# A change to a kernel

A Trainium2 kernel in Tile. Each change is traced through the code before it is run; then its result is given, and at the end why.

## The inputs

From the reference program:

~~~python
D_MODEL = 1024
BATCH = 1
SEQ = 1024
DEPTH = 2
DEC_BATCH = 1
DEC_SEQ = 32
PAST_LEN = 512
CHUNK = 64
Q_BLOCK = 128
N_MIXERS = 2
N_SSD = (DEPTH + 1) // 2
N_SB = DEPTH // 2
SSD_EXPAND = 2
D_INNER = SSD_EXPAND * D_MODEL
SSD_HEADDIM = 64
SSD_HEADS = D_INNER // SSD_HEADDIM
SSD_GROUPS = 8
SSD_HPG = SSD_HEADS // SSD_GROUPS
SSD_STATE = 128
SSD_CONV = 4
CONV_DIM = D_INNER + 2 * SSD_GROUPS * SSD_STATE
D_IN_PROJ = 2 * D_INNER + 2 * SSD_GROUPS * SSD_STATE + SSD_HEADS
SB_HEADS = 16
SB_HEADDIM = D_MODEL // SB_HEADS
SB_SCALE = 1.0 / math.sqrt(SB_HEADDIM)
D_FF = 4 * D_MODEL
EPS = 1e-6
kernel_name = 'hybrid_ssd_stickbreaking_stream_step'
_first_inputs = setup_inputs
_narrow_inputs = setup_inputs
~~~

The reference program's inputs, by name, type and shape:

~~~text
x_prompt: float32 [1, 1024, 1024]
x_sample: float32 [1, 32, 1024]
state_ssm: float32 [1, 1, 32, 64, 128]
state_conv: float32 [1, 1, 3, 4096]
cache_k: float32 [1, 1, 512, 16, 64]
cache_v: float32 [1, 1, 512, 16, 64]
norm_mix: float32 [2, 1024]
norm_mlp: float32 [2, 1024]
ssd_in_w: float32 [1, 1024, 6176]
ssd_conv_w: float32 [1, 4, 4096]
ssd_conv_b: float32 [1, 4096]
ssd_dt_bias: float32 [1, 32]
ssd_a_log: float32 [1, 32]
ssd_d: float32 [1, 32]
ssd_norm_w: float32 [1, 2048]
ssd_out_w: float32 [1, 2048, 1024]
sb_qkv_w: float32 [1, 1024, 3072]
sb_q_gain: float32 [1, 64]
sb_k_gain: float32 [1, 64]
sb_out_w: float32 [1, 1024, 1024]
mlp_up: float32 [2, 1024, 4096]
mlp_down: float32 [2, 4096, 1024]
~~~

## The kernel

This version passes the check below. Parts that the changes do not touch are left out, as marked.

~~~python
from contextlib import ExitStack
import concourse.bass as bass
import concourse.tile as tile
from concourse import mybir
from concourse._compat import with_exitstack
F32 = mybir.dt.float32
F32R = mybir.dt.float32r
BF16 = mybir.dt.bfloat16
AF = mybir.ActivationFunctionType
ALU = mybir.AluOpType
PSUM = bass.MemoryType.PSUM
D = 1024
SEQ = 1024
DEC = 32
T = SEQ + DEC
KD = D // 128
NG = 3
GW = T // NG
GRP = [slice(g * GW, (g + 1) * GW) for g in range(NG)]
# ... lines 20 to 25 left out
C_NMIX = 512
C_NMLP = C_NMIX + 16
# ... lines 28 to 33 left out
C_NW = C_DS + 16
C_QG = C_NW + 16
C_KG = C_QG + 1
C_HALF = C_KG + 1
NC_COLS = C_HALF + 4
def weave(main, side, lead=0):
    n, m = len(main), len(side)
    j = 0
    for i, f in enumerate(main):
        f()
        want = max(i + 1 - lead, 0) * m // (n - lead)
        while j < want:
            side[j]()
            j += 1
    while j < m:
        side[j]()
        j += 1
def late(make, n):
    box = []
    def go(i):
        if i == 0:
            box.extend(make())
            assert len(box) == n, len(box)
        box[i]()
    return [lambda i=i: go(i) for i in range(n)]
@with_exitstack
def hybrid_step(ctx: ExitStack, tc: tile.TileContext, xt, cst, cbf, w_in, w_out, w_up0, w_dn0, w_qkv, w_o,
                w_up1, w_dn1, ssm0, ck, cv, y_o, pssm_o, sssm_o, conv_o, pk_o, v_o):
    nc = tc.nc
    ve, sc, gp, te = nc.vector, nc.scalar, nc.gpsimd, nc.tensor
    dma = nc.sync.dma_start
    cp = ctx.enter_context(tc.tile_pool(name="cp", bufs=1))
    ap = ctx.enter_context(tc.tile_pool(name="ap", bufs=1))
    wp = ctx.enter_context(tc.tile_pool(name="wp", bufs=1))
    hx = ctx.enter_context(tc.tile_pool(name="hx", bufs=1))
    dp = ctx.enter_context(tc.tile_pool(name="dp", bufs=1, space=bass.MemoryType.DRAM))
    cs = cp.tile([128, NC_COLS], F32, name="cs", tag="cs")
    cb16 = cp.tile([128, 320], BF16, name="cb16", tag="cb16")
    ident = cs[:, C_ID:C_ID + 128]
    ones = cs[:, C_ONES:C_ONES + 128]
    blk = cs[:, C_BLK:C_BLK + 128]
    def col(c, n=1):
        return cs[:, c:c + n]
    rstd = ap.tile([128, T], F32, name="rstd", tag="rstd")
    xg = {}
    rota = {"ws": [0, 1], "wh": [0, 1, 2], "wl": [0, 1, 2]}
    def wtile(kind, dt, name):
        n = rota[kind].pop(0)
        rota[kind].append(n)
        return wp.tile([128, 1024], dt, name=f"{kind}_{name}", tag=f"{kind}{n}")
    def load_w(src, name):
        if isinstance(src, bass.AP):
            st = wtile("ws", F32, name)
            dma(st, src)
        else:
            st = src
        hi = wtile("wh", F32R, name)
        lo = wtile("wl", F32R, name)
        sc.activation(hi, st, AF.Copy)
        ve.tensor_tensor(lo, st, hi.bitcast(F32), op=ALU.subtract)
        return hi, lo
    def gemm(src, xs, pp, evac, name, f0=0, w=None, tag="g", gmajor=False, mid=None, step=4):
        box = {}
        nk = len(xs)
        def start():
            box["w"] = w() if callable(w) else load_w(src, name)
            box["ps"] = [pp.tile([128, 512], F32, name=f"ps_{name}_{g}", tag=tag) for g in range(NG)]
        def kstep(k):
            if k == 0:
                start()
            wh, wl = box["w"]
            xh, xl = xs[k]
            c = k * (1024 // nk) + f0
            for i, (a, b) in enumerate(((wh, xh), (wh, xl), (wl, xh))):
                for g in range(NG):
                    te.matmul(box["ps"][g][:, :GW], a[:, c:c + 128], b[:, GRP[g]],
                              start=(k == 0 and i == 0), stop=(k == nk - 1 and i == 2))
            if k == nk - 1:
                if mid:
                    mid()
                for g in range(NG):
                    evac(g, box["ps"][g][:, :GW])
        def gstep(g, k0):
            if k0 == 0:
                if g == 0:
                    box["w"] = w() if callable(w) else load_w(src, name)
                box["ps"] = pp.tile([128, 512], F32, name=f"ps_{name}_{g}", tag=tag)
            wh, wl = box["w"]
            for k in range(k0, min(k0 + step, nk)):
                xh, xl = xs[k]
                c = k * (1024 // nk) + f0
                for i, (a, b) in enumerate(((wh, xh), (wh, xl), (wl, xh))):
                    te.matmul(box["ps"][:, :GW], a[:, c:c + 128], b[:, GRP[g]],
                              start=(k == 0 and i == 0), stop=(k == nk - 1 and i == 2))
            if k0 + step >= nk:
                evac(g, box["ps"][:, :GW])
        if gmajor:
            return [lambda g=g, k=k: gstep(g, k) for g in range(NG) for k in range(0, nk, step)]
        return [lambda k=k: kstep(k) for k in range(nk)]
    def run(thunks):
        for f in thunks:
            f()
    def xsplit(d, x, gain, name):
        h = ap.tile([128, T], F32R, name=f"xh_{name}", tag=f"xh{d}")
        l = ap.tile([128, T], F32R, name=f"xl_{name}", tag=f"xl{d}")
        if gain is None:
            sc.activation(h, x, AF.Copy)
            ve.tensor_tensor(l, x, h.bitcast(F32), op=ALU.subtract)
        else:
            sc.activation(h, x, AF.Copy, scale=gain)
            ve.scalar_tensor_tensor(l, x, gain, h.bitcast(F32), op0=ALU.mult, op1=ALU.subtract)
        xg[d] = (h, l)
    def newton(pss, n, out, m):
        for g, ps in enumerate(pss):
            ve.tensor_scalar(m[:, GRP[g]], ps[:, :GW], 1.0 / n, EPS, op0=ALU.mult, op1=ALU.add)
        rsqrt((m, out))
    def rsqrt(*pairs):
        for m, out in pairs:
            sc.activation(out, m, AF.Ln)
        for m, out in pairs:
            sc.activation(out, out, AF.Exp, scale=-0.5)
        for m, out in pairs:
            ve.scalar_tensor_tensor(m, m, -0.5, out, op0=ALU.mult, op1=ALU.mult)
            ve.tensor_tensor(m, m, out, op=ALU.mult)
            ve.scalar_tensor_tensor(out, m, 1.5, out, op0=ALU.add, op1=ALU.mult)
    def colsum(pp, tag, lhs, x, name):
        out = []
        for g in range(NG):
            ps = pp.tile([128, 512], F32, name=f"ss_{name}{g}", tag=tag)
            te.matmul(ps[:, :GW], lhs, x[:, GRP[g]], start=True, stop=True)
            out.append(ps)
        return out
    class Norm:
# ... lines 167 to 169 left out
        def scratch(self, name):
            return self.tp.tile([128, T], F32, name=f"{name}_{self.name}", tag=self.tag, bufs=self.bufs)
        def add(self, d, x, sq=None, add=None):
            xsplit(d, x, col(self.gain + d), f"{self.name}{d}")
# ... lines 174 to 178 left out
            else:
                sc.activation(s, x, AF.Square)
            if self.n:
                (add or (ve if self.n == KD - 1 else gp)).tensor_tensor(self.acc, self.acc, s, op=ALU.add)
            self.n += 1
        def finish(self, pp, tag="g"):
            newton(colsum(pp, tag, ones, self.acc, self.name), D, rstd, self.acc)
    def ssd_layer():
# ... lines 187 to 189 left out
        st = ExitStack()
        with st:
            sp = st.enter_context(tc.tile_pool(name="sp", bufs=1))
            qp = st.enter_context(tc.tile_pool(name="qp", bufs=2))
            first = ExitStack()
            pg = first.enter_context(tc.tile_pool(name="p0", bufs=6, space=PSUM))
            p1 = first.enter_context(tc.tile_pool(name="p1", bufs=2, space=PSUM))
# ... lines 197 to 200 left out
            w48 = load_w(w_in[48], "i48")
            nm = Norm(C_NMIX, qp, "n0", tag="cv")
            for d in range(KD):
                x = hx.tile([128, T], F32, name=f"x0_{d}", tag=f"h{d}")
                dma(x, xt[d])
                if d == 0:
                    dma(cs, cst)
                nm.add(d, x, gp if d % 2 else sc, ve)
            dma(cb16, cbf)
            SW = 288
# ... lines 211 to 214 left out
            def P32(n):
                return qp.tile([128, SW], F32, name=n, tag=n, bufs=1)
            v, dt, u, s, s2, q, acs, rs = (P32(n) for n in ("dtv", "dt", "dtu", "dts", "dts2", "dtq", "acs", "rs"))
            ve.memset(v[:, 256:SW], 0.0)
            def dt_evac(g, ps):
                t0, t1 = g * GW, (g + 1) * GW
                for sg in range(5):
                    lo, hi = max(256 * sg, t0), min(256 * sg + 256, t1, T)
                    if lo < hi:
                        p0, c0 = (32 * sg, lo - 256 * sg) if sg < 4 else (0, lo - 768)
                        ve.tensor_tensor(v[p0:p0 + 32, c0:c0 + hi - lo], ps[96:128, lo - t0:hi - t0],
                                         rstd[96:128, lo:hi], op=ALU.mult)
            def dt_chain():
                na = qp.tile([128, 1], F32, name="na", tag="na", bufs=1)
                sc.activation(na, col(C_AL), AF.Exp)
                sc.activation(v, v, AF.Identity, bias=col(C_DTB))
                sc.activation(u, v, AF.Abs)
                sc.activation(u, u, AF.Exp, scale=-1.0)
                ve.tensor_scalar(s, u, 2.0, None, op0=ALU.add)
                ve.reciprocal(s, s)
                ve.tensor_tensor(s, s, u, op=ALU.mult)
                sc.activation(s2, s, AF.Square)
                ve.tensor_scalar(q, s2, 2.0 / 17, 2.0 / 15, op0=ALU.mult, op1=ALU.add)
                for c in (13, 11, 9, 7, 5, 3, 1):
                    ve.tensor_tensor(q, q, s2, op=ALU.mult)
                    ve.tensor_scalar(q, q, 2.0 / c, None, op0=ALU.add)
                ve.tensor_tensor(q, q, s, op=ALU.mult)
                ve.scalar_tensor_tensor(dt, v, 0.0, q, op0=ALU.max, op1=ALU.add)
                ve.tensor_scalar(u, dt, na[:, 0:1], -1.0, op0=ALU.mult, op1=ALU.mult)
                gp.memset(rs, 1.0)
                for c in range(3):
                    gp.memset(rs[:, 128 * c:128 * c + 1], 0.0)
# ... lines 247 to 277 left out
            def conv_tile(g, kind):
# ... lines 279 to 283 left out
                def evac(gi, ps):
# ... lines 285 to 309 left out
            def z_tile(g, j):
                fi = 6 * g + 4 + j
                box = {}
                def slot():
                    if g == 7:
                        return hx.tile([128, T], F32, name=f"z_{g}{j}", tag=f"h{j}")
                    return qp.tile([128, T], F32, name=f"z_{g}{j}", tag=f"z{j}", bufs=1)
                def evac(gi, ps):
# ... lines 318 to 321 left out
                    if gi == NG - 1:
                        t = qp.tile([128, T + 6], F32, name=f"zt_{g}{j}", tag="cv", bufs=2)
                        sc.activation(t[:, :T], z, AF.Tanh)
                        ve.scalar_tensor_tensor(z, t[:, :T], 1.0, z, op0=ALU.add, op1=ALU.mult)
                        slots[g, f"z{j}"] = z
                return gemm(w_in[fi], [xg[k] for k in range(KD)], pg, evac, f"i{fi}", gmajor=True)
            def scan_thunks(g):
                out = []
                box = {}
                def stage_a(c):
                    w = 128 if c < 8 else 32
                    tk = slice(128 * c, 128 * c + w)
                    B, C, x0, x1 = (slots[g, k] for k in ("B", "C", "x0", "x1"))
                    ab = qp.tile([128, 4, 128], F32, name=f"ab_{g}_{c}", tag="ab", bufs=3)
                    dma(ab[:, :, :w], acs_d[4 * g:4 * g + 4, tk].partition_broadcast(128))
                    A = pa.tile([128, 512], F32, name=f"pa_{g}_{c}", tag="pa", bufs=2)
# ... lines 338 to 341 left out
                    cbm = qp.tile([128, 128], F32, name=f"cbm_{g}_{c}", tag="cbm")
                    ve.tensor_tensor(cbm[0:w, :w], A[0:w, 0:w], cs[0:w, C_MASK:C_MASK + w], op=ALU.mult)
                    L = qp.tile([128, 4, 128], F32, name=f"L_{g}_{c}", tag="L")
                    for h in range(4):
                        ve.tensor_scalar(L[0:w, h, :w], ab[0:w, h, :w], naT[0:w, c, 4 * g + h:4 * g + h + 1], 0.0,
                                         op0=ALU.add, op1=ALU.min)
                    sc.activation(L[0:w, :, :w], L[0:w, :, :w], AF.Exp)
                    ve.tensor_tensor(L[0:w, :, :w], L[0:w, :, :w], cbm[0:w, None, :w].to_broadcast([w, 4, w]), op=ALU.mult)
                    xd = qp.tile([128, 2, 256], F32, name=f"xd_{g}_{c}", tag="xd")
                    xv = A[0:w, 128:384].rearrange("p (h d) -> p h d", d=64)
                    for i, src in enumerate((dtT, ddT)):
                        ve.tensor_tensor(xd[0:w, i, :].rearrange("p (h d) -> p h d", d=64), xv,
                                         src[0:w, c, 4 * g:4 * g + 4, None].to_broadcast([w, 4, 64]), op=ALU.mult)
                    bt = qp.tile([128, 128], F32, name=f"bt_{g}_{c}", tag="bt")
                    sc.activation(bt[0:w, :], A[0:w, 384:512], AF.Copy)
# ... lines 357 to 361 left out
                def stage_b(c):
                    w = 128 if c < 8 else 32
                    tk = slice(128 * c, 128 * c + w)
                    L, xd, bt, ce = box.pop(c)
                    if c == 8:
                        h = qp.tile([128, 256], F32, name=f"h0_{g}", tag="hst", bufs=3)
                        dma(h, ssm0[g])
# ... lines 369 to 372 left out
                    Bp = pa.tile([128, 512], F32, name=f"pb_{g}_{c}", tag="pb", bufs=2)
                    te.matmul(Bp[:, 256:512], bt[0:w, :], xd[0:w, 1, :], start=True, stop=True)
                    for hd in range(4):
                        o = Bp[64 * (hd % 2):64 * (hd % 2) + 64, 128 * (hd // 2):128 * (hd // 2) + w]
                        te.matmul(o, xd[0:w, 0, 64 * hd:64 * hd + 64], L[0:w, hd, :w], start=True, stop=(h is None))
                        if h is not None:
                            te.matmul(o, h[:, 64 * hd:64 * hd + 64], ce[:, hd, :w], start=False, stop=True)
                    hn = qp.tile([128, 256], F32, name=f"h_{g}_{c}", tag="hst", bufs=3)
                    if h is None:
                        ve.tensor_copy(hn, Bp[:, 256:512])
                    else:
                        ht = qp.tile([128, 256], F32, name=f"ht_{g}_{c}", tag="ht", bufs=1)
                        gp.tensor_tensor(ht.rearrange("p (h d) -> p h d", d=64), h.rearrange("p (h d) -> p h d", d=64),
                                         een[:, 4 * g:4 * g + 4, c, None].to_broadcast([128, 4, 64]), op=ALU.mult)
                        ve.tensor_tensor(hn, ht, Bp[:, 256:512], op=ALU.add)
                    for j in range(2):
                        x = slots[g, f"x{j}"]
                        ve.scalar_tensor_tensor(x[:, tk], x[:, tk], col(C_DS + 2 * g + j), Bp[:, 128 * j:128 * j + w],
                                                op0=ALU.mult, op1=ALU.add)
                    box["h"] = hn
                    if c == 7:
                        dma(pssm_o[g], hn)
                    if c == 8:
                        dma(sssm_o[g], hn)
                for c in range(9):
                    out.append(lambda c=c: stage_a(c))
                    if c > 0:
                        out.append(lambda c=c: stage_b(c - 1))
                out.append(lambda: stage_b(8))
                return out
            def gate(g):
                ys = [slots[g, f"x{j}"] for j in range(2)]
                box = {}
                def scratch(n):
                    return qp.tile([128, T + 6], F32, name=f"{n}_{g}", tag="cv", bufs=2)[:, :T]
                def a():
                    box["s"] = [scratch(f"gs{j}") for j in range(2)]
                    for j in range(2):
                        gp.tensor_tensor(ys[j], ys[j], slots[g, f"z{j}"], op=ALU.mult)
                        sc.activation(box["s"][j], ys[j], AF.Square)
                    gp.tensor_tensor(box["s"][0], box["s"][0], box["s"][1], op=ALU.add)
                def b():
                    newton(colsum(pa, "pb", ones, box["s"][0], f"g{g}"), 256, box["s"][1], box["s"][0])
                def c():
                    for j in range(2):
                        ve.scalar_tensor_tensor(ys[j], ys[j], col(C_NW + 2 * g + j), box["s"][1],
                                                op0=ALU.mult, op1=ALU.mult)
                        dma(yn_d[2 * g + j], ys[j])
                return [a, b, c]
            run(gemm(None, [xg[k] for k in range(KD)], pg, dt_evac, "dt", w=lambda: w48, mid=lambda: nm.finish(p1)))
            run(conv_tile(0, "B"))
            run(conv_tile(0, "C"))
            dt_chain()
            run(conv_tile(0, "x0"))
            run(conv_tile(0, "x1"))
            dt_tokens()
            first.close()
            pg = st.enter_context(tc.tile_pool(name="pg", bufs=4, space=PSUM, reuse_waits="tile"))
            pa = st.enter_context(tc.tile_pool(name="pa", bufs=2, space=PSUM, reuse_waits="tile"))
# ... lines 432 to 443 left out
            dma(conv_o, cvo)
            gt = gate(7)
            gt[0]()
            X = load_x(xt, (2, 3, 4, 5, 0, 1, 6, 7))
            main = []
            for b in range(2):
                main += late(lambda b=b: down_block(w_out[b], load_o(yn_d, b, sp, lambda i: f"pre{i % 2}", 1), X, pg,
                                                    f"o{b}", gmajor=True), 24)
            run(main[:5] + gt[1:2] + main[5:10] + gt[2:] + main[10:])
        return yn_d, X
    def mlp_pools(st, stp, name):
        mp = st.enter_context(tc.tile_pool(name=f"mp{name}", bufs=2, reuse_waits="tile"))
        pp = stp.enter_context(tc.tile_pool(name=f"pp{name}", bufs=8, space=PSUM, reuse_waits="tile"))
        return mp, pp
    def accum(X, d, name, scaled=None, add=None):
        def f(g, ps):
            if scaled:
                v = scaled.tile([128, GW], F32, name=f"sx_{name}{d}{g}", tag="v", bufs=3)
                ve.tensor_tensor(v, ps, rstd[:, GRP[g]], op=ALU.mult)
                add.tensor_tensor(X[d][:, GRP[g]], X[d][:, GRP[g]], v, op=ALU.add)
# ... lines 464 to 475 stand in the diff
                d = 2 * dpair + j
                out += gemm(None, xs, pp, accum(X, d, name, scaled, add), f"{name}_{d}", f0=128 * j,
                            w=lambda dpair=dpair, j=j: weights(dpair, j), gmajor=gmajor, step=step)
                if done:
                    out.append(lambda d=d: done(d))
        return out
    def mlp(X, nm, w_up, w_dn, mp, pp, name, done):
        mids = {}
        def up(f):
            def evac(g, ps):
                if g == 0:
                    mids[f] = (mp.tile([128, T], F32R, name=f"mh_{name}{f}", tag="mh", bufs=6),
                               mp.tile([128, T], F32R, name=f"ml_{name}{f}", tag="ml", bufs=6))
                h, l = mids[f]
                v = mp.tile([128, GW], F32, name=f"v_{name}{f}{g}", tag="v", bufs=3)
                sc.activation(v, ps, AF.Relu)
                sc.activation(h[:, GRP[g]], v, AF.Square)
                gp.tensor_tensor(v, v, v, op=ALU.mult)
                ve.tensor_tensor(l[:, GRP[g]], v, h[:, GRP[g]].bitcast(F32), op=ALU.subtract)
            run(gemm(w_up[f], [xg[k] for k in range(KD)], pp, evac, f"u{name}{f}"))
        for f in range(6):
            up(f)
            if f == 1:
                nm.finish(pp)
                sc.activation(rstd, rstd, AF.Square)
        for b in range(8):
            run(down_block(w_dn[b], [mids[4 * b + i] for i in range(4)], X, pp, f"d{name}{b}",
                           done if b == 7 else None, scaled=mp, add=gp if b < 7 else ve))
            for f in range(4 * b + 6, min(4 * b + 10, 32)):
                up(f)
    def attention(o_d, x_d, aa, pp, close_pp, k0):
        at = aa.enter_context(tc.tile_pool(name="at", bufs=1, reuse_waits="tile"))
        pools = {}
        xs = [xg[k] for k in range(KD)]
        data = {}
# ... lines 511 to 516 stand in the diff
        def operand(hp, n, name):
            pool, tag = places[n + 6 * (hp % 2)]
            return pool.tile([128, SEQ], F32R, name=name, tag=tag)
        def project(hp, j, first=False):
            box = {"r": k0}
            nm = f"{'kqv'[j]}{hp}"
            def stat_tile(shape, name):
                return (pools["w"].tile(shape, F32, name=name, tag="w") if pools else
                        pp.tile(shape, F32, name=name, tag="g"))
            def evac(g, ps):
                if j == 1:
                    q_evac(g, ps)
                else:
                    if g == 0:
                        box["r"] = at.tile([128, T], F32, name=f"raw_{nm}", tag="raw", bufs=2)
                    ve.tensor_tensor(box["r"][:, GRP[g]], ps, rstd[:, GRP[g]], op=ALU.mult)
# ... lines 533 to 542 stand in the diff
                    data[hp, j] = [tuple(operand(hp, n + hd, f"q_{nm}{hd}{n}") for n in (2, 4)) for hd in range(2)]
                    qs = at.tile([128, 2 * DEC], F32, name=f"qs_{hp}", tag="qs", bufs=2)
                    gp.memset(qs, 0.0)
                    data[hp, "qs"] = qs
                sc.activation(box["sq"][:, GRP[g]], ps, AF.Square)
                n = min(GW, SEQ - g * GW)
                t = slice(g * GW, g * GW + n)
                for hd, (h, l) in enumerate(data[hp, j]):
                    a, b = (slice(64 * i, 64 * i + 64) for i in (hd, 1 - hd))
                    sc.activation(h[a, t], ps[a, :n], AF.Copy)
                    ve.tensor_tensor(l[a, t], ps[a, :n], h[a, t].bitcast(F32), op=ALU.subtract)
                    if g == NG - 1:
                        ve.tensor_scalar(data[hp, "qs"][a, DEC * hd:DEC * hd + DEC], ps[a, n:], col(C_QG)[a], None,
                                         op0=ALU.mult)
                        dma(h[b].bitcast(F32), h[a].bitcast(F32))
                        dma(l[b].bitcast(F32), l[a].bitcast(F32))
            def vparts():
                r = box["r"]
                V = at.tile([128, 9, 128], F32, name=f"V_{hp}", tag="V", bufs=2)
                data[hp, "V"] = V
                def tr(c0, n):
                    ps = stat_tile([128, 4, 128], f"vt_{hp}{c0}")
                    w = 32 if c0 == 8 else 128
                    for c in range(c0, c0 + n):
                        te.transpose(ps[0:w, c - c0, :], r[:, 128 * c:128 * c + w], ident)
# ... lines 568 to 574 stand in the diff
                gp.memset(m, 1.0)
                def stat():
                    ps = stat_tile([128, 512], f"ss_{nm}")
                    for c in range(8):
                        te.matmul(ps[:, 2 * c:2 * c + 2], box["sq"][:, 128 * c:128 * c + 128], blk[:, 0:128:64],
                                  start=True, stop=True)
                    for hd in range(2):
                        te.matmul(ps[32 * hd:32 * hd + 32, 16:17], box["sq"][:, SEQ:], blk[:, 64 * hd:64 * hd + 1],
# ... lines 583 to 595 stand in the diff
                rs = at.tile([128, T], F32, name=f"rs_{nm}", tag="rs", bufs=1)
                def stat(g):
# ... lines 598 to 631 stand in the diff
            return b
        class Unit:
            def __init__(self, hp, i, h):
                self.hp, self.i, self.h = hp, i, h
                self.cost = 0.375 * (i + 1) + 0.1
                self.pieces = [(c0, min(4, i + 1 - c0)) for c0 in range(0, i + 1, 4)]
                self.ps, self.wt = {}, {}
            def scores(self):
                hp, i, h = self.hp, self.i, self.h
                k, (qh, ql) = data[hp, 0][h], data[hp, 1][h]
                W = 128 * (i + 1)
                nz = 1 if W <= 512 else 2
                n = W // nz
                qb = slice(128 * i, 128 * i + 128)
                zs = []
                for pc in range(nz):
                    z = pools["z"].tile([128, 512], F32, name=f"z_{hp}{i}{h}{pc}", tag="z")
                    nn = max(n, 256)
                    kc = slice(pc * n, pc * n + nn)
# ... lines 651 to 654 left out
                    zs.append((z, n))
                self.b = stick(zs, W, 128, f"{hp}{i}{h}", data[hp, "scale"][:, :, 2 * i + h:2 * i + h + 1])
            def transposes(self, c0, n):
                nm = f"{self.hp}{self.i}{self.h}{c0}"
                ps = pools["w"].tile([128, 4, 128], F32, name=f"wt_{nm}", tag="w")
                for c in range(n):
                    te.transpose(ps[:, c, :], self.b[:, 128 * (c0 + c):128 * (c0 + c) + 128], ident)
                wt = at.tile([128, 4, 128], F32, name=f"wts_{nm}", tag="wt", bufs=4)
                if c0 == 0:
                    sc.activation(wt[:, :n, :], ps[:, :n, :], AF.Copy)
# ... lines 665 to 667 left out
            def products(self, c0, n):
                hp, i, h = self.hp, self.i, self.h
                V = data[hp, "V"]
                if h == 0 and c0 == 0:
                    data[hp, "o"] = pools["o"].tile([128, 512], F32, name=f"o_{hp}{i}", tag="o")
                o = data[hp, "o"]
# ... lines 674 to 676 left out
                if h == 1 and c0 + n == i + 1:
                    O = at.tile([128, 128], F32, name=f"O_{hp}{i}", tag="O", bufs=2)
                    sc.activation(O, o[:, :128], AF.Copy)
                    dma(o_d[hp, :, 128 * i:128 * i + 128], O)
        class Sample:
            cost = 4.0
# ... lines 683 to 685 left out
            def scores(self):
                hp = self.hp
                k = at.tile([128, PAST], F32, name=f"ck_{hp}", tag="ck", bufs=1)
                dma(k, ck[hp])
                self.cv = at.tile([128, 4, 128], F32, name=f"cv_{hp}", tag="cvs", bufs=1)
                dma(self.cv, cv[hp])
                z0 = pools["z"].tile([128, 512], F32, name=f"zs_{hp}", tag="z")
                z1 = pools["z"].tile([128, 512], F32, name=f"zt_{hp}", tag="z")
                qs = data[hp, "qs"]
                te.matmul(z0[0:64, :PAST], qs, k, start=True, stop=True)
                te.matmul(z1[0:64, :DEC], qs, data[hp, "ks"], start=True, stop=False)
                te.matmul(z1[0:64, :DEC], cb16[:, 0:64], cb16[:, 256:288], start=False, stop=True)
                self.b = stick([(z0, PAST), (z1, DEC)], PAST + DEC, 64, f"s{hp}",
                               data[hp, "scale"][:, :, 16:17])
            def transposes(self, c0, n):
                hp = self.hp
                ps = pools["w"].tile([128, 8, 64], F32, name=f"wt_s{hp}", tag="w")
                for c in range(5):
                    w = 128 if c < 4 else DEC
                    te.transpose(ps[0:w, c, :], self.b[0:64, 128 * c:128 * c + w], ident[0:64, 0:64])
                self.wt = at.tile([128, 5, 64], F32, name=f"wts_s{hp}", tag="wt", bufs=4)
                sc.activation(self.wt[:, 0:4, :], ps[:, 0:4, :], AF.Copy)
                sc.activation(self.wt[0:DEC, 4, :], ps[0:DEC, 4, :], AF.Copy)
            def products(self, c0, n):
                hp, wt = self.hp, self.wt
                o = pools["o"].tile([128, 512], F32, name=f"o_s{hp}", tag="o")
                for c in range(4):
                    te.matmul(o[:, :64], self.cv[:, c, :], wt[:, c, :], start=(c == 0), stop=False)
                te.matmul(o[:, :64], data[hp, "V"][0:DEC, 8, :], wt[0:DEC, 4, :], start=False, stop=True)
                O = at.tile([128, DEC], F32, name=f"Os_{hp}", tag="Os", bufs=2)
                for h in range(2):
# ... lines 717 to 726 stand in the diff
            for hd in range(2):
                te.matmul(ps[32 * hd:32 * hd + 32, 16:17], rstd[0:1, SEQ:], ones[0:1, 0:1], start=True, stop=True)
            em = at.tile([128, 17], F32, name="em", tag="em")
            gp.memset(em, 1.0)
            for r, c in ((128, slice(0, 16)), (64, slice(16, 17))):
# ... lines 732 to 756 stand in the diff
        prev = None
        def out(u):
            while (u.hp, "ready") not in data:
# ... lines 760 to 802 stand in the diff
    def load_x(src, order):
        X = [hx.tile([128, T], F32, name=f"X_{src.tensor.name}{d}", tag=f"h{order[d]}") for d in range(KD)]
        for d in range(KD):
            dma(X[d], src[d])
        return X
    def load_o(src, b, tp, tag, bufs=2, mids=False):
        xs = []
        for i in range(4):
            y = tp.tile([128, T], F32, name=f"yl_{tp.name}{b}{i}", tag=tag(i) if callable(tag) else tag, bufs=bufs)
            dma(y, src[4 * b + i])
            if mids:
                xs.append((tp.tile([128, T], F32R, name=f"yh_{tp.name}{b}{i}", tag="mh", bufs=6),
                           tp.tile([128, T], F32R, name=f"yo_{tp.name}{b}{i}", tag="ml", bufs=6)))
                sc.activation(xs[i][0], y, AF.Copy)
                ve.tensor_tensor(xs[i][1], y, xs[i][0].bitcast(F32), op=ALU.subtract)
            else:
                xsplit(4 * (b % 2) + i, y, None, f"y{b}{i}")
                xs.append(xg[4 * (b % 2) + i])
        return xs
    yn_d, X = ssd_layer()
    x_d = dp.tile([KD, 128, T], F32, name="x_d", tag="x_d")
    o_d = dp.tile([KD, 128, T], F32, name="o_d", tag="o_d")
    stp = ExitStack()
    with ExitStack() as st:
        mp, pp = mlp_pools(st, stp, "a")
        nm = Norm(C_NMLP, mp, "n1")
        nm2 = Norm(C_NMIX + 8, mp, "n2")
        for b in range(2, 4):
            run(down_block(w_out[b], load_o(yn_d, b, mp, "sq", mids=b == 3), X, pp, f"o{b}",
                           (lambda d: nm.add(d, X[d])) if b == 3 else None))
        def done(d):
            dma(x_d[d], X[d])
            nm2.add(d, X[d])
        mlp(X, nm, w_up0, w_dn0, mp, pp, "a", done)
        k0 = hx.tile([128, T], F32, name="raw_k0", tag="h6")
        run(gemm(w_qkv[0], [xg[k] for k in range(KD)], pp,
                 lambda g, ps: ve.tensor_tensor(k0[:, GRP[g]], ps, rstd[:, GRP[g]], op=ALU.mult), "k0",
                 mid=lambda: nm2.finish(pp)))
    with ExitStack() as st:
        X = attention(o_d, x_d, st, pp, stp.close, k0)
    with ExitStack() as st:
        mp, pp = mlp_pools(st, st, "b")
        nm = Norm(C_NMLP + 8, mp, "n3")
        run(down_block(w_o[1], load_o(o_d, 1, mp, "sq", mids=True), X, pp, "p1", lambda d: nm.add(d, X[d])))
        mlp(X, nm, w_up1, w_dn1, mp, pp, "b", lambda d: dma(y_o[d], X[d]))
def _layout(i):
# ... lines 849 to 858 left out
    a["xt"] = np.ascontiguousarray(x.T).reshape(KD, 128, T)
# ... lines 860 to 874 left out
    c[:, C_QG] = np.tile(i["sb_q_gain"][0], 2)
    c[:, C_KG] = np.tile(i["sb_k_gain"][0], 2)
# ... lines 877 to 884 left out
    for g in range(8):
        for s in (4096 + 128 * g, 5120 + 128 * g, 2048 + 256 * g, 2176 + 256 * g, 256 * g, 256 * g + 128):
            f.append(w[:, s:s + 128])
    f.append(w[:, 6048:6176])
# ... lines 889 to 891 left out
    a["w_qkv"] = tiles(qkv, 8, 128)[0]
    a["w_o"] = tiles(i["sb_out_w"][0], 4, 256)
# ... lines 894 to 900 left out
_INS = ["xt", "cst", "cbf", "w_in", "w_out", "w_up0", "w_dn0", "w_qkv", "w_o", "w_up1", "w_dn1", "ssm0", "ck", "cv"]
_OUTS = {"y": (KD, 128, T), "pssm": (8, 128, 256), "sssm": (8, 128, 256), "conv": (128, 32, 6),
         "pk": (8, 128, T), "v": (8, 128, T)}
def kernel(**inputs):
# ... lines 905 to 910 left out
    for n in _INS:
        arrays[f"in_{n}"] = lay[n]
        args.append(nc.dram_tensor(f"in_{n}", lay[n].shape, mybir.dt.from_np(lay[n].dtype), kind="ExternalInput").ap())
    for n, s in _OUTS.items():
        args.append(nc.dram_tensor(f"out_{n}", s, F32, kind="ExternalOutput").ap())
# ... lines 916 to 919 left out
def _unlay(o):
# ... lines 921 to 926 left out
    ps, ss = (c(o[n].transpose(0, 2, 1)).reshape(1, 1, 32, 64, 128) for n in ("pssm", "sssm"))
    heads = (1, 1, -1, 16, 64)
    return (c(y[None, :SEQ]), c(y[None, SEQ:]), ps, c(conv[None, None, 0:3]),
            c(k[:SEQ]).reshape(heads), c(v[:SEQ]).reshape(heads), ss, c(conv[None, None, 3:6]),
            c(k[SEQ:]).reshape(heads), c(v[SEQ:]).reshape(heads))
~~~

## The check

Each version is built for the chip and then run in the instruction-level simulator with its race detector on. The run must end, and the outputs must be finite and agree with the reference within bounds. A version can fail by a data race, a semaphore race, a deadlock, NaN or inf, wrong values, a read of memory that it has not written, or a refusal by the build. The simulator fills memory that was never written with NaN and refuses most reads of bytes that still belong to an earlier tile. Tile gives a tile its slot at its first write; tiles of one tag take their slots in the order in which the code first writes them, while other ready work may be reordered; a deadlock over slots is found when the kernel is built.

## Change 1, to the kernel above

~~~diff
--- before.py
+++ after.py
@@ -464,12 +464,12 @@
             else:
                 ve.tensor_tensor(X[d][:, GRP[g]], X[d][:, GRP[g]], ps, op=ALU.add)
         return f
-    def down_block(src, xs, X, pp, name, done=None, gmajor=False, step=4, scaled=None, add=None):
+    def down_block(src, xs, X, pp, name, done=None, gmajor=False, step=4, scaled=None, add=None, take=None):
         out = []
         box = {}
         def weights(dpair, j):
             if j == 0:
-                box["w"] = load_w(src[dpair], f"{name}_{dpair}")
+                box["w"] = take() if take else load_w(src[dpair], f"{name}_{dpair}")
             return box["w"]
         for dpair in range(4):
             for j in range(2):
@@ -511,6 +511,26 @@
         extras = []
         done = [0]
         spare = [(kind, rota[kind].pop()) for kind in ("wh", "wl", "ws")]
+        todo = [(w_qkv[3 * hp + j], f"{hp}{j}") for hp, j in
+                [(0, 1), (0, 2), (1, 0)] + [t for hp in range(1, 8) for t in ((hp, 1), (hp, 2), (hp + 1, 0))][:-1]]
+        todo += [(w_o[0, i], f"p{i}") for i in range(4)]
+        staged, ready = [], []
+        def fetch():
+            if todo:
+                src, name = todo.pop(0)
+                st = wtile("ws", F32, name)
+                dma(st, src)
+                staged.append((st, name))
+        def split():
+            if staged:
+                ready.append(load_w(*staged.pop(0)))
+                fetch()
+        def later(n, *fs):
+            extras.extend((done[0] + n, f) for f in fs)
+            extras.sort(key=lambda e: e[0])
+        def take(n=10):
+            later(n, split)
+            return ready.pop(0)
         h = [(hx, f"h{i}") for i in range(8)]
         w = [(wp, f"{kind}{i}") for kind, i in spare]
         places = h[:5] + w[:1] + h[5:] + w[1:] + [(at, "qx")]
@@ -533,10 +553,10 @@
                 if g == NG - 1:
                     parts = (kparts, qparts, vparts)[j]()
                     if first:
-                        data[hp, j, "parts"] = parts
+                        data[hp, j, "parts"] = [f for _, f in parts]
                     else:
-                        parts[0]()
-                        extras.extend((done[0] + 3, f) for f in parts[1:])
+                        for n, f in parts:
+                            later(n, f)
             def q_evac(g, ps):
                 if g == 0:
                     box["sq"] = at.tile([128, T], F32, name=f"sq_{nm}", tag="sqq", bufs=1)
@@ -568,7 +588,7 @@
                     sc.activation(V[0:w, c0:c0 + n, :], ps[0:w, :n, :], AF.Copy)
                     if c0 == 8:
                         data[hp, "ready"] = True
-                return [lambda: dma(v_o[hp], r), lambda: tr(0, 4), lambda: tr(4, 4), lambda: tr(8, 1)]
+                return [(0, lambda: dma(v_o[hp], r)), (2, lambda: tr(0, 4)), (3, lambda: tr(4, 4)), (4, lambda: tr(8, 1))]
             def qparts():
                 m, t = (at.tile([128, 17], F32, name=f"{n}_{nm}", tag=n, bufs=2) for n in ("qm", "qt"))
                 sn = at.tile([128, 2, 17], F32, name=f"qn_{nm}", tag="qn", bufs=2)
@@ -583,13 +603,12 @@
                                   start=True, stop=True)
                     for r, c in ((128, slice(0, 16)), (64, slice(16, 17))):
                         ve.scalar_tensor_tensor(m[0:r, c], ps[0:r, c], 1.0 / 64, em[0:r, c], op0=ALU.mult, op1=ALU.add)
-                    km, krs = data[hp, 0, "rms"]
-                    rsqrt((m, t), (km, krs))
+                def norm():
+                    rsqrt((m, t), data[hp, 0, "rms"])
                     for i, f in enumerate((-0.125, 0.125)):
                         ve.tensor_scalar(sn[:, i, :], t, f, None, op0=ALU.mult)
                     data[hp, "scale"] = sn
-                    data[hp, 0, "rest"]()
-                return [stat]
+                return [(2, stat), (3, norm)] + [(11 + i, f) for i, f in enumerate(data[hp, 0, "rest"])]
             def kparts():
                 r = box["r"]
                 m = at.tile([128, T], F32, name=f"sq_{nm}", tag="sq", bufs=1)
@@ -598,34 +617,35 @@
                     ps = stat_tile([128, 512], f"ss_{nm}{g}")
                     te.matmul(ps[:, :GW], blk, m[:, GRP[g]], start=True, stop=True)
                     ve.tensor_scalar(m[:, GRP[g]], ps[:, :GW], 1.0 / 64, EPS, op0=ALU.mult, op1=ALU.add)
-                def rest():
-                    ve.scalar_tensor_tensor(r, r, col(C_KG), rs, op0=ALU.mult, op1=ALU.mult)
-                    data[hp, 0] = []
-                    for hd in range(2):
-                        a, b = (slice(64 * i, 64 * i + 64) for i in (hd, 1 - hd))
-                        h = operand(hp, hd, f"k_{nm}{hd}")
-                        sc.activation(h[a], r[a, :SEQ], AF.Copy, scale=col(C_QG)[a])
-                        ve.scalar_tensor_tensor(h[b], r[a, :SEQ], col(C_QG)[a], h[a].bitcast(F32),
-                                                op0=ALU.mult, op1=ALU.subtract)
-                        data[hp, 0].append(h)
-                    dma(pk_o[hp], r)
-                    ks = at.tile([128, DEC], F32, name=f"ks_{hp}", tag="ks", bufs=2)
-                    ve.tensor_copy(ks, r[:, SEQ:])
-                    data[hp, "ks"] = ks
+                def rest(hd):
+                    if hd == 0:
+                        ve.scalar_tensor_tensor(r, r, col(C_KG), rs, op0=ALU.mult, op1=ALU.mult)
+                        dma(pk_o[hp], r)
+                        ks = at.tile([128, DEC], F32, name=f"ks_{hp}", tag="ks", bufs=2)
+                        ve.tensor_copy(ks, r[:, SEQ:])
+                        data[hp, "ks"] = ks
+                        data[hp, 0] = []
+                    a, b = (slice(64 * i, 64 * i + 64) for i in (hd, 1 - hd))
+                    h = operand(hp, hd, f"k_{nm}{hd}")
+                    sc.activation(h[a], r[a, :SEQ], AF.Copy, scale=col(C_QG)[a])
+                    ve.scalar_tensor_tensor(h[b], r[a, :SEQ], col(C_QG)[a], h[a].bitcast(F32),
+                                            op0=ALU.mult, op1=ALU.subtract)
+                    data[hp, 0].append(h)
                 data[hp, 0, "rms"] = (m, rs)
-                data[hp, 0, "rest"] = rest
-                return [lambda: sc.activation(m, r, AF.Square)] + [lambda g=g: stat(g) for g in range(NG)]
+                data[hp, 0, "rest"] = [lambda: rest(0), lambda: rest(1)]
+                return [(1, lambda: sc.activation(m, r, AF.Square))] + [(3 + g, lambda g=g: stat(g)) for g in range(NG)]
             if hp == j == 0:
-                return kparts()
-            return gemm(w_qkv[3 * hp + j], xs, pp if first else pools["g"], evac, nm, gmajor=not first, step=1)
+                return [f for _, f in kparts()]
+            return gemm(None, xs, pp if first else pools["g"], evac, nm, w=(lambda: ready.pop(0)) if first else take,
+                        gmajor=not first, step=1)
         def stick(z, W, np_, nm, sn):
             p = at.tile([128, SEQ], F32, name=f"p_{nm}", tag="p", bufs=2)
             b = at.tile([128, SEQ], F32, name=f"b_{nm}", tag="b", bufs=3)
-            c = 0
-            for ps, w in z:
-                sc.activation(p[0:np_, c:c + w], ps[0:np_, :w], AF.Sigmoid, scale=sn[0:np_, 0])
-                sc.activation(b[0:np_, c:c + w], ps[0:np_, :w], AF.Sigmoid, scale=sn[0:np_, 1])
-                c += w
+            for t, f in ((p, 0), (b, 1)):
+                c = 0
+                for ps, w in z:
+                    sc.activation(t[0:np_, c:c + w], ps[0:np_, :w], AF.Sigmoid, scale=sn[0:np_, f])
+                    c += w
             ve.tensor_tensor_scan(p[0:np_, 1:W][:, ::-1], p[0:np_, 1:W][:, ::-1], p[0:np_, 1:W][:, ::-1], 1.0,
                                   op0=ALU.mult, op1=ALU.bypass)
             gp.tensor_tensor(b[0:np_, 0:W - 1], b[0:np_, 0:W - 1], p[0:np_, 1:W], op=ALU.mult)
@@ -717,10 +737,13 @@
                     r = slice(64 * h, 64 * h + 64)
                     sc.activation(O[r], o[r, DEC * h:DEC * h + DEC], AF.Copy)
                 dma(o_d[hp, :, SEQ:], O)
-        with tc.manual_schedule(engines={mybir.EngineType.PE}):
+        fetch()
+        split()
+        with tc.manual_schedule(engines={mybir.EngineType.PE, mybir.EngineType.Activation}):
             kp = project(0, 0, True)
             run(project(0, 1, True))
             kp[0]()
+            split()
             ps = pp.tile([128, 512], F32, name="ps_em", tag="g")
             for c in range(8):
                 te.matmul(ps[:, 2 * c:2 * c + 2], rstd[0:1, 128 * c:128 * c + 128], ones[0:1, 0:2], start=True, stop=True)
@@ -732,25 +755,30 @@
                 sc.activation(em[0:r, c], ps[0:r, c], AF.Square, scale=EPS ** -0.5)
             ve.reciprocal(em, em)
             gv = project(0, 2, True)
-            run(gv[:1] + kp[1:] + data[0, 1, "parts"] + gv[1:])
-            run(project(1, 0, True))
+            qp = data[0, 1, "parts"]
+            run(gv[:1] + kp[1:] + qp[:2] + [split] + gv[1:])
+            run(qp[2:])
+            run(project(1, 0, True) + [split])
             close_pp()
             for n, b in (("g", 2), ("z", 3), ("w", 2), ("o", 1)):
                 pools[n] = aa.enter_context(tc.tile_pool(name=f"at{n}", bufs=b, space=PSUM, reuse_waits="tile"))
-        extras += [(3, f) for f in data[1, 0, "parts"]]
+        for n, f in enumerate(data[1, 0, "parts"]):
+            later(3 + n, f)
         units = []
         for hp in range(8):
             units += [Sample(hp)] + [Unit(hp, i, h) for i in range(8) for h in range(2)]
         per = len(units) // 8
         STEP = 0.447
         X = []
-        def fill(steps, n):
-            for _ in range(min(n, len(steps))):
-                while extras and extras[0][0] <= done[0]:
+        steps = []
+        for hp in range(1, 8):
+            for h, j in ((hp, 1), (hp, 2), (hp + 1, 0)):
+                if h < 8:
+                    steps += late(lambda h=h, j=j: project(h, j), NG * KD)
+        def fill(n):
+            for _ in range(n):
+                if extras and extras[0][0] <= done[0]:
                     extras.pop(0)[1]()
-                    if steps:
-                        steps.pop(0)()
-                        done[0] += 1
                 if steps:
                     steps.pop(0)()
                     done[0] += 1
@@ -760,43 +788,43 @@
                 extras.pop(0)[1]()
             for pc in u.pieces:
                 u.products(*pc)
-        with tc.manual_schedule(engines={mybir.EngineType.PE}):
+        with tc.manual_schedule(engines={mybir.EngineType.PE, mybir.EngineType.Activation}):
             units[0].scores()
             units[1].scores()
-            run(data[0, 2, "parts"][:3])
-            extras.insert(0, (2, data[0, 2, "parts"][3]))
+            first = data[0, 2, "parts"]
+            run(first[:3])
+            later(2, first[3])
             for hp in range(8):
                 mine = units[per * hp:per * hp + per]
                 if hp < 7:
-                    steps = project(hp + 1, 1) + project(hp + 1, 2) + (project(hp + 2, 0) if hp < 6 else [])
+                    share = round(len(steps) / (7 - hp))
                 else:
                     X += load_x(x_d, range(8))
-                    steps = down_block(w_o[0], load_o(o_d, 0, at, "raw", 2), X, pools["g"], "p0", gmajor=True, step=1)
-                later = steps[48:] if hp == 7 else []
-                steps = steps[:48] if hp == 7 else steps
-                all_steps, given, spent = len(steps), 0, 0.0
-                total = sum(u.cost for u in mine) + STEP * all_steps
+                    steps += down_block(None, load_o(o_d, 0, at, "raw", 2), X, pools["g"], "p0", gmajor=True, step=1,
+                                        take=lambda: take(20))
+                    share = 60
+                given, spent = 0, 0.0
+                total = sum(u.cost for u in mine) + STEP * share
                 for n, u in enumerate(mine):
                     if per * hp + n + 2 < len(units):
                         units[per * hp + n + 2].scores()
                     spent += u.cost
                     want = round((total * (n + 1) / per - spent) / STEP)
-                    k = max(0, min(want, all_steps) - given)
+                    k = max(0, min(want, share) - given)
+                    if n == per - 1:
+                        k = share - given
                     given += k
-                    fill(steps, k // 2)
+                    fill(k // 2)
                     for pc in u.pieces:
                         u.transposes(*pc)
-                    fill(steps, k - k // 2)
+                    fill(k - k // 2)
                     if prev:
                         out(prev)
                     prev = u
-                if hp == 7:
-                    fill(steps, 4)
-                    out(prev)
-                steps += later
-                fill(steps, len(steps))
-            for _, f in extras:
-                f()
+            fill(4)
+            out(prev)
+            while steps or extras:
+                fill(1)
         for kind, n in spare:
             rota[kind].append(n)
         return X
~~~

### Trace

1. The diff, hunk by hunk.
- `down_block` gains `take`, a source of split weights.
- `attention` gains `todo`, `staged`, `ready`, `fetch`, `split`, `later`, `take`. They touch tags `ws*`, `wh*`, `wl*`.
- `evac` schedules parts with their own offsets.
- `vparts`, `qparts`, `kparts` return (offset, thunk) pairs. `norm` leaves `stat`, and `rest` becomes two halves. Tags involved include `raw`, `sq`, `rs`, `ks`, `qm`, `qt`, `qn` and the operand places.
- `stick` issues all `p` sigmoids, then all `b` sigmoids.
- Activation joins PE in `manual_schedule`. The prologue gets `split` calls.
- One `steps` list for heads 1 to 7; `fill` pops at most one extra per trip; shares come from `round(len(steps) / (7 - hp))`, and head 7 gets 60. The tail is `while steps or extras: fill(1)`.

2. Weight count. `todo` holds (0,1),(0,2),(1,0), then 21 entries less the last, which is 20, then four `w_o[0, i]`: 27. Consumers are three prologue projections, 20 projections in `steps` and four dpairs: 27. Their order is the same: q, v, next k, and finally p0 to p3.

3. Does `load_w` accept a staged tile? `isinstance(src, bass.AP)` sends a source AP to the DMA, and the `else` takes `st = src`. The name passed is a string. Two arguments come from `*staged.pop(0)`, so the call shape matches.

4. Slots: `spare` removes one number per kind, leaving two `wh`, two `wl`, one `ws`. The first `split` fills A with (0,1) and fetches (0,2). After `project(0,1)` is all issued, `split` fills B. After `gv[:1]` took B, `split` fills A, whose readers are all earlier in code. After `project(1,0)` the trailing `split` fills B. In the stream, `take` pops B and schedules a split 10 later, which writes A, last read by the previous projection. Each projection lasts 24 steps, so `ready` is refilled before the next take. `ws` is rewritten only after `load_w` has read it, since `fetch()` follows it inside `split`.

5. Down block: nk = 4, step 1, three groups, so 12 steps per d and 24 per dpair. `take(20)` splits at +20, before +24. p0 is split at +10 of project (7,2).

6. Could the tail loop spin for ever? `done[0] += 1` stands inside `if steps:`, so an extra due in the future with no steps left would never pop. The last take is at D and its split is due at D+20. The last step brings `done` to D+24. All other extras are due earlier, about 483 against a final 576. The loop ends.

7. Windows. 480 steps give shares 69, 68, 69, 68, 69, 68, 69; cumulative 69, 137, 206, 274, 343, 411, 480. `k = share - given` at the last unit makes them exact, so no projection step is left when `load_o` replaces `xg` at head 7.

8. Are the head's operands written before the scores that look two units ahead? q_7 ends at step 455, so `rest` halves are due at 466 and 467. `Sample(7).scores` comes at n = 15 of window 6. Total is 32.6 + 0.447·69 = 63.4; after n = 14, spent is 26.4 and want is (55.98 − 26.4)/0.447 = 66, so step 477. That is later than 467, and the queue holds only a few extras. Head 1: 34 and 35 against about 66. Head 2: about 107 against 134. Head 6: about 395 against 408. `data[hp, "ks"]`, `"scale"` and both k tiles exist in time.

9. Are slots overwritten while old heads still need them? q_h's first operand write is at 72(h−1)+7: q_2 at 79, window 1 begins at 69; q_7 at 439, window 6 begins at 411. All scores of head h−2 precede it. k operands come later still. `V_h` is written after the last `out` of h−2, which falls at n = 0 of window h−1.

10. `raw`, bufs=2: v_1 is first written at step 31, while k_1 lives until `rest(1)` at about 35; v_0 went at the first few steps, so two are live. `sq` and `rs` have one buffer: written for k_h, last read at norm and `rest(0)`, before k_{h+1}'s parts. `sqq` ends at `stat`, +2. `qm`, `qt`, `qn` have two.

11. Head 7's `load_o` writes four `raw` tiles while `tr` thunks of v_7 are still pending in `extras`. Does in-order Activation close a cycle? k_7's slot is free by then. y0 takes it, is split by Activation and Vector, and frees it for y1, and so on; v_7's slot is not needed under allocation from the free slots. The earlier version also put its k = 0 and k = 1 matmuls ahead of the v_7 transposes on ordered PE, needing y0 and y1, so ordering Activation adds no dependence on the held slot. `ready` for head 7 is set in the six steps at n = 1, or by the pop loop in `out`.

12. Other tiles under ordered Activation: `b` bufs=3 holds n, n+1, n+2; `wt` bufs=4 holds two pieces each for u and prev; `p` and PSUM `z` are consumed inside `stick`; `o` is copied before its next tile. Code order is therefore executable with these buffers.

13. X at head 7: 60 steps cover d = 0 to 4, tags h0 to h4, which head 6 held. `fill(4)` reaches the first group of d = 5 (h5), held by head 7's k, whose scores are all earlier in code.

14. Prologue order: `kp[1:]` computes k statistics before `qp[:2]` runs `stat` and `norm`. `em` is finished by then. `rest` is registered by `kparts` before `qparts` reads it, and `run(qp[2:])` precedes `units[0].scores()`. `rsqrt((m, t), data[hp, 0, "rms"])` receives two pairs. `first[3]`, due at 2, sorts before the k_1 parts due at 3 and later, so `out` reaches it first.

15. Names: `places` is built before `h` is rebound; the old local `later` is gone; `take=lambda: take(20)` resolves to attention's function. `stick` only reorders writes to disjoint columns, and the scan follows both.

16. Forecast. No fault is found. The riskiest new access is the early rewrite of `wh`/`wl` by `split` under ordered Activation; `later(n, split)` in `take`, with two slots and 24 steps per consumer, closes it. The remaining doubt is a slot deadlock around `raw` at head 7. A pass is expected.

Verdict before the run: it passes the check (chance of passing: 77 in 100).

### Result

The version deadlocked.

~~~text
DeadlockException: Deadlock detected!
Tile ws_01_16051 (needed by I-16052, InstDMACopy from kernel.py::87) is waiting for a slot of tag 'ws0' of pool 'wp' (bufs=1); all of that tag's slots are held by ws_01_16049.
Tile qs_2_17409 (needed by I-17410, InstMemset from kernel.py::565) is waiting for a slot of tag 'qs' of pool 'at' (bufs=2); all of that tag's slots are held by qs_0_16143, qs_1_16568.
Tile qm_q2_17526 (needed by I-17529, InstMemset from kernel.py::595) is waiting for a slot of tag 'qm' of pool 'at' (bufs=2); all of that tag's slots are held by qm_q0_16166, qm_q1_16689.
Tile ck_1_17206 (needed by I-17207, InstDMACopy from kernel.py::709) is waiting for a slot of tag 'ck' of pool 'at' (bufs=1); all of that tag's slots are held by ck_0_16432.
Tile cv_1_17208 (needed by I-17209, InstDMACopy from kernel.py::711) is waiting for a slot of tag 'cvs' of pool 'at' (bufs=1); all of that tag's slots are held by cv_0_16434.
If the tiles on a line above must be live at the same time, raise bufs= for their tag or give some of them another tag.
  line 944, in kernel: with tile.TileContext(nc) as tc:
~~~

## Trying a fix

The first line of the message decides: `ws_01_16049` holds `ws0`, and `ws_01_16051` wants it for a DMA at line 87. Counted down the listing, line 87 is `dma(st, src)` in `load_w`. So the staged tile of `fetch` passed `isinstance(src, bass.AP)`, and `load_w` made a second `ws_01`. `spare` had left one `ws` number, so both share `ws0` with bufs=1: the copy needs a second slot, yet the first is freed only after that copy has read it. The change's `load_w(*staged.pop(0))` set this off, and step 3 took the wrong branch. The `qs`, `qm`, `ck` and `cvs` lines are later work stalled behind it. `load_w` must be told that its source is already loaded; the type cannot tell. No other printed call passes a tile.

~~~diff
--- before.py
+++ after.py
@@ -82,6 +82,6 @@
         rota[kind].append(n)
         return wp.tile([128, 1024], dt, name=f"{kind}_{name}", tag=f"{kind}{n}")
-    def load_w(src, name):
-        if isinstance(src, bass.AP):
+    def load_w(src, name, loaded=False):
+        if isinstance(src, bass.AP) and not loaded:
             st = wtile("ws", F32, name)
             dma(st, src)
@@ -524,5 +524,5 @@
         def split():
             if staged:
-                ready.append(load_w(*staged.pop(0)))
+                ready.append(load_w(*staged.pop(0), loaded=True))
                 fetch()
         def later(n, *fs):
~~~

With `loaded=True` the staged tile is split in place, so `ws0` has one holder, and `fetch()` refills it after both readers. Other callers keep their path, and no tile is added. The remaining risk is a second deadlock that the first hid: at head 7 four `raw` tiles pass through the slot that k_7 leaves while v_7 holds the other, under ordered Activation. Recounting puts k_7's release at steps 466 to 468, before `load_o` at 480, so a pass is likely. Chance of passing: 82 in 100.

The patched version passed the check.

The run confirms that splitting the staged tile in place ends the deadlock, and that no second fault stops the check; the patched version was not run on a chip. The patch cures the fault: it drops a needless tile and copy, adds no order, and keeps the early fetch and split. The count for `raw` at head 7 agrees with the pass, but no run tested it alone. No other printed call of `load_w` needs mending.

## Why change 1 failed

The rule comes from the message and the check's slot rule: a slot is given at a tile's first write, so a copy whose source holds the only slot of its destination's tag waits on itself. Before the change every printed call of `load_w` passed a DRAM weight, for which the type test is right, and none asked it to split a tile already in SBUF.

On a chip. The build stops while the instructions are being ordered, so no program exists and nothing reaches a chip.

The trace in hindsight. Step 3 went wrong: "the `else` takes `st = src`" assumed that a pool tile is not a `bass.AP`, without checking the branch condition. Printed code raised the doubt: whole tiles, a slice of `ab` and DRAM weights are all handed to `dma` alike, and `wtile` returns `wp.tile(...)` unwrapped. No printed call had used the `else` before. The tile's class itself is not printed. Following the other branch with the single `ws` number that step 4 had counted shows the fault at the first `split()`.

Step 4's "`ws` is rewritten only after `load_w` has read it" is therefore false for the version as run: `load_w` asks for the slot itself. Step 16 placed the remaining doubt on `raw` at head 7, far from the fault.

Step 6's "about 483" for all other extras omits the down block's earlier splits, due at 500, 524 and 548. The loop still ends, since the last is due at 572 and `done` reaches 576. The counts in steps 2 and 7 hold.

To carry over. When a change first passes a pool tile to a helper that branches on its argument's type, trace both branches and count the slots each takes. A branch that allocates another tile of the source's own tag with one slot, and copies from the source into it, cannot be scheduled.
